# A change to a kernel

A Trainium2 kernel in raw Bass. Each change is traced through the code before it is run; then its result is given, and at the end why.

## The inputs

From the reference program:

~~~python
D_MODEL = 1024
BATCH = 1
SEQ = 512
DEPTH = 1
GRID_W = 64
HEAD_DIM = 64
A_HEADS = D_MODEL // (2 * HEAD_DIM)
A_KV_HEADS = A_HEADS // 4
A_WINDOW = 128
A_BLOCK = 128
B_HEADS = D_MODEL // (2 * HEAD_DIM)
B_KH_MAX = 8
B_KW = 16
D_FF = 4 * D_MODEL
EPS = 1e-6
A_WIDTH = A_HEADS * HEAD_DIM
A_KV_WIDTH = A_KV_HEADS * HEAD_DIM
B_WIDTH = B_HEADS * HEAD_DIM
IN_WIDTH = A_WIDTH + 2 * A_KV_WIDTH + 3 * B_WIDTH + 2 * D_MODEL
DEPTH_2 = 2
N_HEADS = D_MODEL // 128
QK_NOPE_DIM = 64
QK_ROPE_DIM = 32
QK_HEAD_DIM = QK_NOPE_DIM + QK_ROPE_DIM
V_HEAD_DIM = 64
ATTN_WIDTH = N_HEADS * V_HEAD_DIM
Q_LORA_RANK = D_MODEL // 4
KV_LORA_RANK = D_MODEL // 4
ROPE_THETA = 10000.0
Q_BLOCK = 128
FOURIER_WIDTH = D_MODEL // 2
FOURIER_GROUP_DIM = 128
N_FOURIER_GROUPS = FOURIER_WIDTH // FOURIER_GROUP_DIM
N_BRANCHES = 2
NORM_EPS = 1e-6
IN_WIDTH_2 = (Q_LORA_RANK + KV_LORA_RANK + QK_ROPE_DIM + ATTN_WIDTH
            + 2 * FOURIER_WIDTH + N_BRANCHES * D_MODEL)
def setup_inputs(seed=0):
    out = dict(first_inputs(seed))
    for name, value in second_inputs(seed + 1).items():
        if name != "x":
            out[name + "_2"] = value
    return out
def setup_inputs(seed=0):
    import zlib
    import numpy as np
    out = dict(_drawn_inputs(seed))
    spreads = {}
    factors = {'norm_mix': 8.0,
     'b_gate': 8.0,
     'sink': 8.0,
     'rpb': 6.852,
     'norm_mlp': 3.139,
     'norm_final': 2.822,
     'norm_g_2': 4.31,
     'q_latent_g_2': 8.0,
     'kv_latent_g_2': 8.0,
     'w_uq_2': 3.374,
     'q_head_g_2': 8.0,
     'k_head_g_2': 8.0,
     'b_merge_2': 8.0}
    for name, (base, spread) in spreads.items():
        noise = np.random.default_rng([zlib.crc32(name.encode()), seed]).standard_normal(out[name].shape)
        drawn = base * np.exp(spread * noise) if base else spread * noise
        out[name] = __import__('jax').numpy.asarray(drawn.astype(out[name].dtype))
    for name, factor in factors.items():
        out[name] = (out[name] * factor).astype(out[name].dtype)
    return out
~~~

## The kernel

This version passes the check below. Parts that the changes do not touch are left out, as marked.

~~~python
from contextlib import ExitStack
import numpy as np
import concourse.bass as bass
from concourse import mybir
F32 = mybir.dt.float32
F32R = mybir.dt.float32r
ALU = mybir.AluOpType
ACT = mybir.ActivationFunctionType
AX_X = mybir.AxisListType.X
P = 128
SEQ = 512
D = 1024
KT = D // P
TT = SEQ // P
HEADS = 8
HD = 64
HALF = HEADS // 2
# ... lines 18 to 20 left out
QK = 96
NOPE = 64
ROPE = 32
# ... lines 24 to 29 left out
SCOL = 256
GB = 4
# ... lines 32 to 40 left out
B_KEYS = (slice(0, 2), slice(1, 3), slice(2, 4), slice(3, None, -3))
# ... lines 42 to 59 left out
S_A, S_B, S_N2, S_NF, S_L, SL = 2, 34, 66, 68, 69, 36
U_A, U_B, U_L, UL = 0, 32, 64, 32
AHEAD = 3
# ... lines 63 to 69 stand in the diff
X_AT = ((0, 1, 2), (3, 4, 5), (6, 7), ())
PAR_DMAS = 6 + LAYERS * 9
class Num:
    def __init__(self, k, *terms):
        self.k, self.terms = k, tuple(t for t in terms if not isinstance(t[0], int))
        self.k += sum(t[0] * t[1] for t in terms if isinstance(t[0], int))
    def __add__(self, n):
        return Num(self.k + n, *self.terms)
    def __sub__(self, n):
        return self + (-n)
    def __mod__(self, m):
        assert all(per % m == 0 for _, per in self.terms)
        return self.k % m
    def __floordiv__(self, m):
        assert all(per % m == 0 for _, per in self.terms)
        return Num(self.k // m, *((r, per // m) for r, per in self.terms))
    def __mul__(self, m):
        return Num(self.k * m, *((r, per * m) for r, per in self.terms))
    def due(self):
        return self.k > 0
    def value(self):
        v = self.k
        for r, per in self.terms:
            v = r * per + v
        return v
# ... lines 95 to 98 left out
        K = Core()
        K.a, K.out = a, out
# ... lines 101 to 117 left out
def allocate(nc, ctx, K):
# ... lines 119 to 122 left out
    K.lp_all = sb("lp_all", [P, LAYERS, LP_N], F32)
    K.r4 = sb("r4", [P, TT], F32)
    K.v4 = sb("v4", [P, TT], F32)
    K.d4 = sb("d4", [P, TT], F32)
    K.lat_v = sb("lat_v", [P, 2 * TT], F32)
    K.lat_d = sb("lat_d", [P, 2 * TT], F32)
    K.lat_r = sb("lat_r", [P, 2 * TT], F32)
    K.nm = sb("nm", [P, 4], F32)
    raw0 = (nc.sbuf_base + 31) // 32 * 32
    assert raw0 % 2048 == 0
    K.raw = sb("raw", [P, 2, SLAB], F32)
    K.w = sb("w", [P, 2, 2, SLAB], F32R)
    K.x = sb("x", [P, KT, SEQ], F32)
    K.gx = sb("gx", [P, 2, KT, SEQ], F32R)
    K.rstd = sb("rstd", [P, SEQ], F32)
    K.sumsq = sb("sumsq", [P, SEQ], F32)
    K.sq = sb("sq", [P, 2, SEQ], F32)
    K.t = sb("t", [P, 3, SEQ], F32)
    p0 = nc.sbuf_base
# ... lines 142 to 145 left out
    K.ident = sb("ident", [P, P], F32)
    K.ones = sb("ones", [P, P], F32)
    K.rope = sb("rope", [P, TT, ROPE], F32)
    K.head_gain = sb("head_gain", [P, 2, 4], F32)
    K.lp = sb("lp", [P, LP_N], F32)
    K.hs = sb("hs", [P, 2, TT * HEADS], F32)
    K.hd_ = sb("hd_", [P, 2, TT * HEADS], F32)
    K.hr = sb("hr", [P, 2, TT * HEADS], F32)
    K.gains = sb("gains", [P, 4, KT], F32)
    K.norm_all = sb("norm_all", [P, LAYERS + 1, KT], F32)
    K.norm_next = sb("norm_next", [P, KT], F32)
    K.bg = sb("bg", [P, 2 * KT], F32)
    K.sink = sb("sink", [P, HEADS], F32)
    K.den = sb("den", [P, 4], F32)
    K.rden = sb("rden", [P, 4], F32)
    K.prior = sb("prior", [P, TT], F32)
    K.prior2 = sb("prior2", [P, TT], F32)
    K.zeros = sb("zeros", [P, 1], F32)
    K.spare = sb("spare", [P, 1], F32)
    K.unused = sb("unused", [P, 1], F32)
    def at(name, kb, shape, dt, start=None):
        off = (a0 if start is None else start) + kb * 1024
        return nc.alloc_sbuf_tensor_at(name, shape, dt, offset=int(off))
    pt0 = at("pt0", 0, [P, 2, TT, 2, P], F32R, p0)
    K.pt = {"L": [pt0, at("pt1_l", 0, [P, 2, TT, 2, P], F32R, raw0)]}
    K.pt["A"] = K.pt["B"] = [pt0, at("pt1", 0, [P, 2, TT, 2, P], F32R, raw0 + SLAB * 4)]
    K.hsq = at("hsq", 0, [P, 2, HEADS * QK], F32, p0)
    K.sraw = at("sraw", 0, [P, SCOL + SEQ], F32, p0)
    K.outside = at("outside", 6, [P, TAB // P], F32, p0)
    K.rt = at("rt", 6, [P, 2, 2 * P], F32, p0)
    K.qa = at("qa", 0, [P, 2, HALF, SEQ], F32R)
    K.qsa = at("qsa", 0, [P, 2, HALF, SEQ], F32R)
    K.ka = at("ka", 16, [P, 2, SEQ], F32R)
    K.ka1 = at("ka1", 0, [P, 2, SEQ], F32R, raw0)
    K.va = at("va", 20, [P, 2, TT, P], F32R)
    K.qb = at("qb", 24, [P, 2, HALF, SEQ], F32R)
    K.qsb = at("qsb", 24, [P, 2, HALF, SEQ], F32R)
    K.kvb = at("kvb", 40, [P, 2 * 2 * HALF * SEQ], F32R)
    K.kb1 = K.w[:, 0, :, :].rearrange("p h (t s) -> p h t s", t=HALF)
    n = 2 * HALF * SEQ
    K.kb = K.kvb[:, 0:n].rearrange("p (h t s) -> p h t s", h=2, t=HALF)
    K.vb = K.kvb[:, n:2 * n].rearrange("p (h t s) -> p h t s", h=2, t=TT)
    K.big = K.kvb[:, :].rearrange("p (h t s) -> p h t s", h=2, t=KT)
    K.biasa = at("biasa", 74, [P, 2, 3 * P], F32)
    K.biasb = at("biasb", 77, [P, 2, 3, KH * WINDOW], F32)
    K.sig1 = at("sig1", 74, [P, 4, SEQ], F32)
    K.sumsq_f = at("sumsq_f", 0, [P, SEQ], F32)
    K.sq_f = at("sq_f", 2, [P, 2, SEQ], F32)
    K.xin = at("xin", 24, [P, TT, D], F32)
    K.xout = at("xout", 0, [P, TT, D], F32)
    K.v = at("v", 0, [P, 2, TT, SEQ], F32R)
    K.vp = at("vp", 0, [P, TT, HEADS, 2, HD], F32R)
    K.qk = at("qk", 16, [P, 2, TT, HEADS * QK], F32)
    K.ab = at("ab", 40, [P, 2, 2, TT, SCOL], F32R)
    K.qkh = K.ab[:, :, :, :, :].rearrange("p r h t s -> p (r h t s)").rearrange(
        "p (r q h s) -> p r q h s", r=2, q=2, h=2)
    K.u = at("u", 56, [P, 2, 4, SEQ], F32R)
    K.kpe = at("kpe", 78, [P, SEQ], F32)
    K.z = at("z", 72, [P, 4, SEQ], F32)
    K.sw = at("sw", 80, [P, 2, SCOL], F32R)
    K.alt = at("alt", 82, [P, SEQ], F32R)
    K.sig2 = at("sig2", 16, [P, 4, SEQ], F32)
# ... lines 208 to 213 stand in the diff
    K.S = [ctx.enter_context(nc.psum_tensor(f"S{i}", [P, 512], F32)) for i in range(2)]
    K.T = [ctx.enter_context(nc.psum_tensor(f"T{i}", [P, 512], F32)) for i in range(2)]
    K.tabs = [nc.dram_tensor(f"bias_table{i}", (TAB,), F32).ap() for i in range(2)]
    K.rows = nc.dram_tensor("bias_rows", (3 * BLOCK * BIAS_ROWS * WINDOW,), F32).ap()
    K.x_in = [semaphore(f"x_in{i}") for i in range(4)]
    K.qa_in = [semaphore(f"qa_in{i}") for i in range(4)]
    K.qa_used = semaphore("qa_used")
    K.gain_full = semaphore("gain_full")
    K.gain0_ok = semaphore("gain0_ok")
    K.ident_in = semaphore("ident_in")
    K.gain_in = semaphore("gain_in")
    K.par_in = semaphore("par_in")
    K.ones_ok = semaphore("ones_ok")
    K.zero_ok = semaphore("zero_ok")
    K.tab_filled = semaphore("tab_filled")
    K.tab_in = semaphore("tab_in")
    K.w_hi = semaphore("w_hi")
    K.w_lo = semaphore("w_lo")
    K.group_in = semaphore("group_in")
    K.group_hi = semaphore("group_hi")
    K.group_lo = semaphore("group_lo")
    K.fold_ok = semaphore("fold_ok")
    K.va_full = semaphore("va_full")
    K.ka1_in = semaphore("ka1_in")
    K.ka_in = semaphore("ka_in")
    K.kb1_in = semaphore("kb1_in")
    K.kb_in = semaphore("kb_in")
    K.pt_zero = semaphore("pt_zero")
    K.tile_full = semaphore("tile_full")
    K.tile_out = semaphore("tile_out")
    K.split_hi = semaphore("split_hi")
    K.split_lo = semaphore("split_lo")
    K.s_full = semaphore("s_full")
    K.s_taken = semaphore("s_taken")
    K.sq_ok = semaphore("sq_ok")
    K.sum_ok = semaphore("sum_ok")
    K.gx_hi = semaphore("gx_hi")
    K.gx_lo = semaphore("gx_lo")
    K.stat_sqrt = semaphore("stat_sqrt")
    K.prior_ok = semaphore("prior_ok")
    K.prior_diag = semaphore("prior_diag")
    K.prior_full = semaphore("prior_full")
    K.prior_taken = semaphore("prior_taken")
    K.gain_ok = semaphore("gain_ok")
    K.next_ok = semaphore("next_ok")
    K.stat_rec = semaphore("stat_rec")
    K.stat_diag = semaphore("stat_diag")
    K.x_gain = semaphore("x_gain")
    K.x_fin = semaphore("x_fin")
    K.exp_ok = semaphore("exp_ok")
# ... lines 264 to 355 left out
class Heads:
    def __init__(self, K, kind, layer=0):
# ... lines 358 to 364 left out
        self.f0 = Num(F_L + 40, (layer, FL)) if kind == "L" else None
        self.K = K
    def where(self, n):
        h, i = n // TT % HEADS, n % TT
        lo, hi = {"A": (max(0, i - 1), min(TT, i + 2)), "B": B_CHUNKS[i], "L": (0, TT)}[self.at(n)]
        return h // 2, h % 2, i, lo, hi
    def at(self, n):
        return self.kind[n // (HEADS * TT)]
# ... lines 373 to 381 stand in the diff
        return self.u0 // 2 + m + 1
    def last_of(self, n):
        return (n - 6) // TT if n >= 6 and n % TT == 2 else None
    def turned(self, n):
        h = n // TT + 2
        return h if self.kind == "L" and n % TT == TT - 1 and h < HEADS else None
# ... lines 388 to 391 left out
    def first(self, n):
        return 1 if self.at(n) == "A" else 0
# ... lines 394 to 401 left out
def program_sync(nc, sp, K):
# ... lines 403 to 599 left out
    for t in range(TT):
        sp.wait_ge(K.tile_out, g_end + 2 * t + 2)
        sp.dma_start(os_[:, t, :], K.xout[:, t, :]).then_inc(K.out_done, 16)
    sp.wait_ge(K.out_done, 16 * TT)
def program_pool(nc, pool, K):
    nc.gpsimd.memset(K.outside[:, :], MASKED).then_inc(K.zero_ok, 1)
    nc.gpsimd.memset(K.ones[:, :], 1.0).then_inc(K.ones_ok, 1)
    def sums(norm):
        for k in range(1, KT):
# ... lines 609 to 611 left out
            nc.gpsimd.tensor_tensor(K.sumsq[:, :], K.sumsq[:, :], K.sq[:, k % 2, :], ALU.add).then_inc(K.sum_ok, 1)
    def probabilities(A):
        for n in range(A.total):
            _, _, _, lo, hi = A.where(n)
            c = slice(A.first(n), A.first(n) + (hi - lo) * P)
            pool.wait_ge(K.rden_ok, (A.u0 + n + 1).value())
            p = K.t[:, n % 3, c]
            nc.gpsimd.tensor_tensor(p, p, K.rden[:, n % 4:n % 4 + 1].broadcast_to([P, (hi - lo) * P]),
# ... lines 620 to 625 stand in the diff
                clear_a()
            if A.at(n) == "B":
# ... lines 628 to 638 left out
    def scaled_x(k):
        pool.wait_ge(K.prior_taken, 1)
        pool.wait_ge(K.x_gain, k + 1)
        nc.gpsimd.tensor_tensor(K.x[:, k, :], K.x[:, k, :], K.sumsq[:, :], ALU.mult).then_inc(K.x_fin, 1)
    def mixed(sig, h0, g0):
        for m in range(2):
            pool.wait_ge(K.tile_out, (g0 + 4 + 2 * m + 2).value())
# ... lines 646 to 655 left out
    def rotate(l, q, i):
# ... lines 657 to 665 left out
        if r.due():
            pool.wait_ge(K.rope_ok, r.value())
        nc.gpsimd.tensor_tensor(ra, x1, sin, ALU.mult).then_inc(K.rope_ok, 1)
        nc.gpsimd.tensor_tensor(rb, x2, sin, ALU.mult).then_inc(K.rope_ok, 1)
        nc.gpsimd.tensor_tensor(x1, x1, cos, ALU.mult).then_inc(K.rope_ok, 1)
        nc.gpsimd.tensor_tensor(x2, x2, cos, ALU.mult).then_inc(K.rope_ok, 1)
        pool.wait_ge(K.rope_ok, (r + 4).value())
        nc.gpsimd.tensor_tensor(x1, x1, rb, ALU.subtract).then_inc(K.rope_ok, 1)
        nc.gpsimd.tensor_tensor(x2, x2, ra, ALU.add).then_inc(K.rope_ok, 1)
    def key_scaled(l, h):
        if h == 0:
            pool.wait_ge(K.head_scaled, l + 1)
            pool.wait_ge(K.rope_ok, 24 * (l + 1))
        v = K.qk[:, 1, :, h * QK:(h + 1) * QK]
        r = K.hr[:, 1, :].rearrange("p (t h) -> p t h", t=TT)[:, :, h:h + 1]
        nc.gpsimd.tensor_tensor(v, v, r.broadcast_to([P, TT, QK]), ALU.mult).then_inc(K.key_ok, 1)
    def z_summed(l, t):
        for e in range(2):
# ... lines 684 to 691 stand in the diff
        c = slice(i * n, (i + 1) * n)
        if i == 0:
            pool.wait_ge(K.w_hi, (j + 1 + QA_MORE).value())
        if i == TT - 1:
            pool.wait_ge(K.w_lo, (j + QA_MORE).value())
            pool.wait_ge(K.low_ok, (TT - 1) * (l + 1))
        nc.gpsimd.tensor_tensor(K.w[:, s, 1, c], K.raw[:, s, c], K.w[:, s, 0, c].bitcast(F32),
                                ALU.subtract).then_inc(K.w_lo if i == TT - 1 else K.low_ok, 1)
    def silu_f(l, t):
        pool.wait_ge(K.sig_ok, (sig_num(l, t) + 1).value())
        nc.gpsimd.tensor_tensor(K.z[:, t, :], K.z[:, t, :], sig_f(K, t), ALU.mult).then_inc(K.pool_ok, 1)
# ... lines 703 to 716 left out
    for l in range(LAYERS):
        for i, (one, two) in enumerate(((K.sq[:, 0, :], K.sq[:, 1, :]), (K.hsq[:, 0, 0:SEQ], K.hsq[:, 1, 0:SEQ]))):
# ... lines 719 to 723 left out
            rotate(l, q, 1)
        for t in range(4):
# ... lines 726 to 734 stand in the diff
                z_summed(l, HALF - 1)
            pool.wait_ge(K.sig_ok, (sig_num(l, 4 + t) + 1).value())
            nc.gpsimd.tensor_tensor(K.sq[:, t % 2, :], K.sq[:, t % 2, :], K.t[:, t % 3, :],
                                    ALU.mult).then_inc(K.pool_ok, 1)
            pool.wait_ge(K.pool_ok, Num(4 + 2 * t + 1, (l, 12)).value())
            if t in (0, HALF - 1):
                pool.wait_ge(K.z_sum, l * HALF + (HALF - 1 if t == 0 else HALF))
            nc.gpsimd.tensor_tensor(K.t[:, t % 3, :], K.sq[:, t % 2, :], K.z[:, t, :],
                                    ALU.mult).then_inc(K.pool_ok, 1)
# ... lines 744 to 752 left out
def program_act(nc, act, K):
# ... lines 754 to 761 left out
    def load_table(function):
        nc.scalar.activation(K.unused[:, :], K.ident[:, 0:1], function)
# ... lines 764 to 776 left out
    def final_tile(k, ready):
        act.wait_ge(K.tile_out, ready.value())
# ... lines 779 to 785 left out
        nc.scalar.activation(K.gx[:, 0, k, :], K.x[:, k, :], ACT.Copy,
# ... lines 787 to 790 left out
    def hi(dst, src):
        nc.scalar.activation(dst, src, ACT.Copy).then_inc(K.split_hi, 1)
# ... lines 793 to 801 stand in the diff
            width = A.first(n) + (hi_ - lo) * P
            act.wait_ge(K.s_taken, (S + n + 1).value())
            if (U + n - 2).due():
                act.wait_ge(K.trans_full, (U + n - 2).value())
            nc.scalar.activation(K.t[:, n % 3, 0:width], K.sq[:, n % 2, 0:width], ACT.Exp, bias=K.nm[:, n % 4:n % 4 + 1],
                                 scale=-1.0, accum_out=K.den[:, n % 4:n % 4 + 1]).then_inc(K.exp_ok, 1)
        def out_hi(h):
            act.wait_ge(K.pv_done, A.pairs(2 * h + 1).value())
# ... lines 810 to 812 left out
            nc.scalar.activation(A.rows(h, q[r, 0, t, :]), A.in_order(h, K.G[A.g_out(h) % GB][r, :]),
                                 ACT.Copy).then_inc(K.y_hi, 1)
        def half_out(h):
            act.wait_ge(K.pv_done, A.pairs(2 * h + 1).value())
            moved = 2 * 16 * (A.layer * HALF + h // 2)
            if moved:
# ... lines 819 to 834 stand in the diff
                (half_out if A.kind == "L" else out_hi)(A.last_of(n))
            if n + 2 < A.total and (n or meanwhile is None):
                exps(n + 2)
# ... lines 838 to 840 left out
            if A.pairs(m - 2).due():
                act.wait_ge(K.pv_done, A.pairs(m - 2).value())
            nc.scalar.activation(K.pt[A.at(n)][m % 2][:, 0, lo:hi_, e, :],
                                 K.T[(U + n) % 2][:, 0:(hi_ - lo) * P].rearrange("p (k c) -> p k c", c=P),
                                 ACT.Copy).then_inc(K.pt_hi, 1)
# ... lines 846 to 935 left out
    for l in range(LAYERS):
# ... lines 937 to 963 left out
        for i in range(4):
            if i < 2:
                split(j + 6 + i, f + 20 + 2 * i)
            for k in range(2 * i, 2 * i + 2):
                if k == 5:
                    split(j + 9, f + 26, cut=dft_part)
                for n in HEAD_SQUARES[k]:
                    q, t = divmod(n, TT)
                    act.wait_ge(K.tile_out, (g + (4, 12)[q] + 2 * t + 2).value())
# ... lines 973 to 978 left out
                if i < 2:
                    for m in {0: (), TT - 1: (TT - 2, TT - 1)}.get(k, (k - 1,)):
# ... lines 981 to 983 left out
                        hi(K.u[:, 0, m, :], K.sq[:, m % 2, :])
                else:
                    act.wait_ge(K.tile_out, (g + 20 + k + 1).value())
                    act.wait_ge(K.split_lo, (h + 12 + TT).value())
                    sigmoid(sig_f(K, k - 4), K.z[:, k - 4, :])
# ... lines 989 to 1022 stand in the diff
        for i in range(2):
            split(j + 11 + i, f + 56 + 2 * i)
            for t in range(2 * i, 2 * i + 2):
                act.wait_ge(K.pool_ok, Num(4 + 2 * t - 2, (l, 12)).value())
                act.wait_ge(K.tile_out, (g + 64 + t + 1).value())
                sigmoid(K.sq[:, t % 2, :], K.t[:, t % 3, :])
# ... lines 1029 to 1043 left out
def program_vector(nc, dve, K):
# ... lines 1045 to 1057 left out
    def lo_gain(dst, src, gain, hi, done):
        nc.vector.scalar_tensor_tensor(out=dst, in0=src, scalar=gain, in1=hi.bitcast(F32), op0=ALU.mult,
                                       op1=ALU.subtract).then_inc(done, 1)
# ... lines 1061 to 1065 left out
    def psum(g):
        return K.G[g % GB]
    def normed(dst, g, f, scale=1.0, to=("",)):
        full(f)
        places = zip(in_places(to, dst, psum(g)[:, :]), in_places(to, dst, K.rstd[:, :]))
        for (dst, src), (_, rstd) in places:
            if to[0] == "vb":
                part = nc.vector.tensor_tensor(dst, src, rstd, ALU.mult)
# ... lines 1074 to 1102 left out
    def layer_stat(l, s, meanwhile):
# ... lines 1104 to 1111 left out
        nc.vector.tensor_tensor(K.prior2[:, :], K.prior[:, :], K.prior[:, :], ALU.mult).then_inc(K.prior_ok, 1)
        dve.wait_ge(K.s_full, (s + 1).value())
        dve.wait_ge(K.prior_ok, Num(2, (l, 4)).value())
        nc.vector.scalar_tensor_tensor(out=K.v4[:, :], in0=K.S[s % 2][:, 0:TT], scalar=1.0 / D, in1=K.prior2[:, :],
                                       op0=ALU.mult, op1=ALU.mult).then_inc(K.s_taken, 1)
# ... lines 1117 to 1121 left out
        nc.vector.tensor_tensor(K.r4[:, :], K.r4[:, :], K.prior[:, :], ALU.mult).then_inc(K.prior_ok, 1)
        dve.wait_ge(K.prior_ok, Num(4, (l, 4)).value())
        spread(s)
        dve.wait_ge(K.prior_full, 1)
        nc.vector.tensor_copy(K.sumsq[:, :], K.T[1][:, :]).then_inc(K.prior_taken, 1)
# ... lines 1127 to 1135 stand in the diff
            h, kind = n // TT % HEADS, A.at(n)
            t, e, i, b0, b1 = A.where(n)
            c = slice(A.first(n), A.first(n) + (b1 - b0) * P)
            first, scale = 3.0e38, -1.0
            if (U + n - 1).due():
                dve.wait_ge(K.exp_ok, (U + n - 1).value())
            if kind == "A":
# ... lines 1143 to 1146 left out
                first = K.sink[:, head:head + 1]
# ... lines 1148 to 1158 left out
        def rden(n):
            c = slice(n % 4, n % 4 + 1)
            dve.wait_ge(K.exp_ok, (U + n + 1).value())
            nc.vector.reciprocal(K.rden[:, c], K.den[:, c]).then_inc(K.rden_ok, 1)
        def out(h):
# ... lines 1164 to 1168 left out
            nc.vector.tensor_tensor(A.rows(h, q[r, 1, t, :]), A.in_order(h, psum(g)[r, :]),
                                    A.rows(h, q[r, 0, t, :]).bitcast(F32), ALU.subtract).then_inc(K.tile_out, 1)
# ... lines 1171 to 1176 left out
                                    K.pt[A.at(n)][m % 2][:, 0, b0:b1, e, :].bitcast(F32), ALU.subtract).then_inc(K.pt_lo, 1)
        if A.kind == "L":
# ... lines 1179 to 1195 stand in the diff
                scores(n + AHEAD)
            if A.kind != "L" and A.last_of(n) is not None:
                out(A.last_of(n))
            if n + 2 < total:
                rden(n + 2)
            low(n)
        if A.kind != "L":
# ... lines 1203 to 1231 left out
    def in_lo(k):
        _, _, form, to = IN_TILES[k]
        src = K.T[turns(k) % 2][:, :] if form == "turn" else in_src(K, k)
        if form == "q":
            dve.wait_ge(K.split_hi, H_IN + k + 1)
            for high, low, of in in_halves(K, to, src):
                part = nc.vector.tensor_tensor(low, of, high.bitcast(F32), ALU.subtract)
# ... lines 1239 to 1317 left out
    for l in range(LAYERS):
# ... lines 1319 to 1397 left out
        for i in range(4):
# ... lines 1399 to 1402 left out
            for k in range(2 * i, 2 * i + 2):
# ... lines 1404 to 1408 left out
                if k == HEAD_ROOT - 1:
                    dve.wait_ge(K.head_red, Num(2 * TT, (l, 2 * TT)).value())
                    nc.vector.tensor_scalar(K.hs[:, :, :], K.hs[:, :, :], 1.0 / QK, EPS, ALU.mult, ALU.add).then_inc(K.head_v, 1)
# ... lines 1412 to 1428 left out
                if k == HEAD_ROOT:
                    head_roots()
# ... lines 1431 to 1437 stand in the diff
            nc.vector.tensor_copy(y[:, 0::half], of[:, 0:half + 1:half]).then_inc(K.tile_out, 1)
        gi, ab, heads = 28, 0, Heads(K, "L", l)
        for stage, grp in FOURIER:
            if stage == "dim":
# ... lines 1442 to 1448 stand in the diff
                    gi += 1
                if grp >= 2:
# ... lines 1451 to 1466 stand in the diff
        for i in range(2):
            split(j + 11 + i)
# ... lines 1469 to 1493 left out
def program_pe(nc, pe, K):
    def product(bank, pairs, stop_sem):
        for i, (lhs, rhs) in enumerate(pairs):
            mm = nc.tensor.matmul(bank, lhs, rhs, start=(i == 0), stop=(i == len(pairs) - 1))
        if stop_sem is not None:
            mm.then_inc(stop_sem, 1)
    def bank(g):
        if (g - GB + 1).due():
            pe.wait_ge(K.tile_out, (g - GB + 1).value())
        return K.G[g % GB]
    def fm(g, w, x, kts=KT, ready=None):
        b = bank(g)
        for k in range(kts):
            if ready is not None:
                ready(k)
            for i, (p, q) in enumerate(PASSES):
                mm = nc.tensor.matmul(b[:, :], w(p, k), x(q, k), start=(k == i == 0),
                                      stop=(k == kts - 1 and i == len(PASSES) - 1))
        mm.then_inc(K.tile_full, 1)
    def slab_ready(j):
        pe.wait_ge(K.w_lo, (j + 1 + QA_MORE).value())
# ... lines 1515 to 1527 left out
    def stat_sum(norm, s, sums=K.sumsq):
# ... lines 1529 to 1531 left out
        for t in range(TT):
            mm = nc.tensor.matmul(K.S[s % 2][:, t:t + 1], sums[:, t * P:(t + 1) * P], K.ones[:, 0:1],
# ... lines 1534 to 1540 left out
    def turn(A, h):
        pe.wait_ge(K.key_ok, HEADS * A.layer + h + 1)
        for q in range(2):
            b = bank(A.g_qk(h) + q)
            for t in range(TT):
                mm = nc.tensor.transpose(b[0:QK, t * P:(t + 1) * P], K.qk[:, q, t, h * QK:(h + 1) * QK], K.ident[:, :])
            mm.then_inc(K.tile_full, 1)
    def attention(A, meanwhile=None):
        U, S = A.u0, A.s0
        total = A.total
        def scores(n):
            t, e, i, b0, b1 = A.where(n)
            h, kind = n // TT % HEADS, A.at(n)
            r = slice(e * HD, (e + 1) * HD)
            w = (b1 - b0) * P
            qs = slice(i * P, (i + 1) * P)
# ... lines 1557 to 1564 left out
            if kind == "A":
                keys = K.ka if e else K.ka1
                pairs = [(K.qsa[:, e, t, qs], keys[:, q, b0 * P:b1 * P]) for q in range(2)]
            elif kind == "B":
                keys = K.kb if e else K.kb1
                pairs = [(K.qsb[:, e, t, qs], blocks_of(keys[:, q, t, :])[:, B_KEYS[i]]) for q in range(2)]
# ... lines 1571 to 1577 stand in the diff
            product(dst, pairs, K.s_full)
        def transposes(n):
            _, _, _, b0, b1 = A.where(n)
# ... lines 1581 to 1583 left out
            for k in range(b1 - b0):
                c = A.first(n) + k * P
                mm = nc.tensor.transpose(K.T[(U + n) % 2][:, k * P:(k + 1) * P], K.t[:, n % 3, c:c + P], K.ident[:, :])
            mm.then_inc(K.trans_full, 1)
        def values(m):
# ... lines 1589 to 1594 left out
            kind, cleared = A.at(2 * m), m - HEADS * TT // 2
# ... lines 1596 to 1599 left out
            if kind == "L":
                for k in range(TT):
                    for q in range(2):
                        mm = nc.tensor.matmul(out[:, :, :], K.vp[:, k, h, :, :].rearrange("p r c -> p (r c)"),
                                              K.pt[kind][m % 2][:, q, k, :, :], start=(k == q == 0), stop=(k == TT - 1 and q == 1))
                mm.then_inc(K.pv_done, 1)
                return
            for i, k in enumerate(range(a0, b1)):
                for p, q in PASSES:
                    v = {"A": lambda: K.va[:, p, k, :], "B": lambda: K.vb[:, p, (k + m % 2) % TT, t * P:(t + 1) * P]}[kind]()
                    mm = nc.tensor.matmul(out[:, :, :], v, K.pt[kind][m % 2][:, q, k, :, :], start=(i == p == q == 0),
                                          stop=(k == b1 - 1 and (p, q) == PASSES[-1]))
# ... lines 1612 to 1620 stand in the diff
            if n + AHEAD < total:
                scores(n + AHEAD)
            transposes(n)
            if n >= 3 and n % 2 == 1:
                values(n // 2 - 1)
            if A.turned(n + 1) is not None:
                turn(A, A.turned(n + 1))
# ... lines 1628 to 1645 left out
    def x_turned(k):
# ... lines 1647 to 1649 left out
        for t in range(TT):
            mm = nc.tensor.transpose(x_bank(K, k)[:, t * P:(t + 1) * P], K.xin[:, t, k * P:(k + 1) * P], K.ident[:, :])
        mm.then_inc(K.tile_full, 1)
    def qa_part(k, t):
# ... lines 1654 to 1656 left out
        for i, (p, q) in enumerate(PASSES):
            mm = nc.tensor.matmul(K.G[t][:, :], w[:, p, k % HALF, t, :], gx(q, k), start=(k == i == 0),
# ... lines 1659 to 1715 left out
    for l in range(LAYERS):
# ... lines 1717 to 1738 left out
        for i, sums in enumerate((K.sq[:, 0, :], K.hsq[:, 0, 0:SEQ])):
            for t in range(TT):
                mm = nc.tensor.matmul(K.S[(s + 3) % 2][:, i * TT + t:i * TT + t + 1], sums[:, t * P:(t + 1) * P],
                                      K.ones[:, 0:1], start=True, stop=True)
        mm.then_inc(K.s_full, 1)
        pe.wait_ge(K.split_lo, (h + 4).value())
        for i, n in enumerate((HEADS * QK // 2, SEQ)):
            slab_ready(j + 3 + i)
            w = K.w[:, (j + 3 + i) % 2, :, 0:4 * n].rearrange("p h (k c) -> p h k c", k=2)
            for t in range(TT):
                for half in range(2):
                    b = bank(g + 4 + 8 * i + 2 * t + half)
                    pairs = [(K.u[:, p, 2 * i + k, t * P:(t + 1) * P], w[:, q, k, half * n:(half + 1) * n])
# ... lines 1752 to 1754 left out
                    product(b[:, 0:n], pairs, K.tile_full)
            if i == 0:
                for t in range(TT):
                    mm = nc.tensor.transpose(K.T[0][:, t * ROPE:(t + 1) * ROPE], K.kpe[0:ROPE, t * P:(t + 1) * P],
                                             K.ident[0:ROPE, 0:ROPE])
                mm.then_inc(K.kpe_full, 1)
# ... lines 1761 to 1766 stand in the diff
                pe.wait_ge(K.split_lo, (h + 12 + grp + 1).value())
                for half in range(2):
                    b = bank(g + gi)
                    for i, t in enumerate((2 * half, 2 * half + 1)):
                        pairs = [(K.u[:, p, grp, t * P:(t + 1) * P], K.sw[:, q, 0:SCOL]) for p, q in PASSES]
                        product(b[:, i * SCOL:(i + 1) * SCOL], pairs, K.tile_full if i else None)
                    gi += 1
# ... lines 1774 to 1796 stand in the diff
        def branches_ready():
            pe.wait_ge(K.split_lo, (h + 24).value())
# ... lines 1799 to 1803 left out
    for k in range(2 * TT):
        b = bank(g + k)
        pe.wait_ge(K.tile_out, (g if k % 2 else g - KT // 2).value())
        for i in range(KT // 2):
            kt = (k % 2) * (KT // 2) + i
            mm = nc.tensor.transpose(b[:, i * P:(i + 1) * P], K.x[:, kt, (k // 2) * P:(k // 2 + 1) * P], K.ident[:, :])
# ... lines 1810 to 1815 stand in the diff
    return ap.rearrange("p (k n) -> p k n", k=TT)[:, :, 0:SEQ // 2 + 2]
def out_halves(K, t):
# ... lines 1818 to 1820 left out
def fourier_tile(grp, at="dim"):
    n = 28
    for stage, of in FOURIER:
        n += 1 if stage == "seq" else 2
        if (stage, of) == (at, grp):
            return n
# ... lines 1827 to 1863 left out
~~~

## The check

Each version is built for the chip and then run in the instruction-level simulator with its race detector on. The run must end, and the outputs must be finite and agree with the reference within bounds. A version can fail by a data race, a semaphore race, a deadlock, NaN or inf, wrong values, a read of memory that it has not written, or a refusal by the build. The simulator fills memory that was never written with NaN and refuses most reads of bytes that still belong to an earlier tile.

## Change 1, to the kernel above

~~~diff
--- before.py
+++ after.py
@@ -63,7 +63,8 @@
 LP_MERGE, LP_LAT, LP_HEAD = 0, 2 * KT, 2 * KT + 4
 LP_N = LP_HEAD + 2 * QK
 PASSES = ((0, 0), (0, 1), (1, 0))
-FOURIER = (("dim", 0), ("dim", 1), ("seq", 0), ("dim", 2), ("seq", 1), ("dim", 3), ("seq", 2), ("turn", 0), ("seq", 3))
+FOURIER = (("dim", 0), ("dim", 1), ("seq", 0), ("dim", 2), ("seq", 1), ("turn", 0), ("dim", 3), ("seq", 2), ("seq", 3))
+BRANCH_AT = {5: 2, 9: 3}
 HEAD_SQUARES = ((0, 1), (2, 3), (4, 5), (6, 7), (), (), (), ())
 HEAD_ROOT = 4
 SUM_AT = (14, 22, 30)
@@ -208,6 +209,9 @@
     K.m2 = at("m2", 24, [P, 2, KT, SEQ], F32R)
     K.halves = at("halves", 0, [P, 2, SEQ], F32, raw0 + SLAB * 4)
     K.z_low = at("z_low", 4, [P, 2, SEQ], F32, raw0 + SLAB * 4)
+    K.ab_last = at("ab_last", 0, [P, 2, TT, SCOL], F32R, p0)
+    K.odd = at("odd", 0, [P, 2, SEQ // 2], F32, raw0)
+    K.unfolded = at("unfolded", 2, [P, 2, SEQ], F32, raw0)
     K.last_halves = at("last_halves", 24, [P, 2, SEQ], F32)
     K.last_z_low = at("last_z_low", 28, [P, SEQ], F32)
     K.G = [ctx.enter_context(nc.psum_tensor(f"G{i}", [P, 512], F32)) for i in range(GB)]
@@ -373,9 +377,9 @@
     def g_out(self, h):
         return self.g0 + (h if self.kind != "L" else (6 + 3 * h if h < HEADS - 2 else 2 * HEADS + h))
     def g_qk(self, h):
-        return self.g0 + (3 * h - 1 if h < 2 else 4 + 3 * (h - 2))
+        return self.g0 + (6 * h - 4 if h < 2 else 4 + 3 * (h - 2))
     def f_qk(self, h, q):
-        return self.f0 + (2 * h if h else -1) + q + 1
+        return self.f0 + (2 * h if h else -4) + q + 1
     def split(self, h, q):
         return self.qk0 + 2 * h + q + 1
     def pairs(self, m):
@@ -620,6 +624,8 @@
                                     ALU.mult).then_inc(K.probs_ok, 1)
             if A.kind == "L" and n % TT == 1 and n // TT + 2 < HEADS:
                 key_scaled(A.layer, n // TT + 2)
+            if A.kind == "L" and n == 1:
+                fourier_gated(A.layer, TT - 1)
             if A.kind == "L" and n in SUM_AT:
                 z_summed(A.layer, SUM_AT.index(n))
             if A.at(n) == "A" and n == 1:
@@ -684,8 +690,10 @@
             pool.wait_ge(K.z_in[e], 2 * 16 * (l * HALF + t + 1))
         nc.gpsimd.tensor_tensor(K.z[:, t, :], K.z[:, t, :], out_halves(K, t)[1], ALU.add).then_inc(K.z_sum, 1)
     def fourier_gated(l, grp):
+        if grp == 0:
+            pool.wait_ge(K.pool_ok, Num(4, (l, 12)).value())
         pool.wait_ge(K.tile_out, Num(G_L + fourier_tile(grp, "seq"), (l, GL)).value())
-        nc.gpsimd.tensor_tensor(K.z[:, grp, :], K.t[:, (grp + 2) % 3, :], K.z[:, grp, :], ALU.mult).then_inc(K.fz_ok, 1)
+        nc.gpsimd.tensor_tensor(K.z[:, grp, :], K.unfolded[:, grp % 2, :], K.z[:, grp, :], ALU.mult).then_inc(K.fz_ok, 1)
     def slab_low(l, i):
         j = Num(J_L + 10, (l, JL))
         s, n = j % 2, SLAB // TT
@@ -726,9 +734,10 @@
             silu_f(l, t)
             if t % 2:
                 key_scaled(l, t // 2)
-        for grp in range(TT):
+        for grp in range(TT - 1):
             fourier_gated(l, grp)
-            slab_low(l, grp)
+            for i in range(2 * grp, 2 * grp + 2) if grp < 2 else ():
+                slab_low(l, i)
         probabilities(Heads(K, "L", l))
         for t in range(HALF):
             if t == 2:
@@ -793,9 +802,9 @@
     def qk_hi(A, h):
         for q in range(2):
             act.wait_ge(K.tile_full, A.f_qk(h, q).value())
-            nc.scalar.activation(K.qkh[0:QK, h % 2, q, 0, :], K.G[(A.g_qk(h) + q) % GB][0:QK, :], ACT.Copy,
+            nc.scalar.activation(K.qkh[0:QK, 1 - h % 2, q, 0, :], K.G[(A.g_qk(h) + q) % GB][0:QK, :], ACT.Copy,
                                  scale=1.0 if q else K.head_gain[0:QK, 0, A.layer:A.layer + 1]).then_inc(K.qk_hi, 1)
-    def attention(A, meanwhile=None, first=None):
+    def attention(A, meanwhile=None, first=None, branch=None):
         U, S = A.u0, A.s0
         def exps(n):
             _, _, _, lo, hi_ = A.where(n)
@@ -819,16 +828,17 @@
                 act.wait_ge(K.z_in[h % 2], moved)
             nc.scalar.activation(out_halves(K, h // 2)[0][:, h % 2, :], K.G[A.g_out(h) % GB][:, :], ACT.Copy).then_inc(K.tile_out, 1)
         exps(0)
+        exps(1)
         if A.kind == "L":
+            first()
             qk_hi(A, 1)
-        exps(1)
-        if first is not None:
-            first()
         if meanwhile is not None:
             exps(2)
         for n in range(A.total):
             if n == 1 and meanwhile is not None:
                 meanwhile()
+            if A.kind == "L" and n in BRANCH_AT:
+                branch(BRANCH_AT[n])
             if A.turned(n) is not None:
                 qk_hi(A, A.turned(n))
             if A.last_of(n) is not None:
@@ -989,34 +999,38 @@
         def fourier_hi(grp):
             act.wait_ge(K.fz_ok, Num(grp + 1, (l, TT)).value())
             hi(K.u[:, 0, grp, :], K.z[:, grp, :])
+        def odd_part(grp):
+            n = fourier_tile(grp, "seq")
+            act.wait_ge(K.tile_full, (f + n).value())
+            if grp >= 2:
+                act.wait_ge(K.tile_out, (g + fourier_tile(grp - 2, "seq")).value())
+            nc.scalar.activation(K.odd[:, grp % 2, :], K.G[(g + n - 1) % GB][:, SEQ // 2:SEQ],
+                                 ACT.Copy).then_inc(K.fq_ok, 1)
         gi, heads = 28, Heads(K, "L", l)
         for stage, grp in FOURIER:
-            if (stage, grp) == ("seq", 2):
-                load_table(ACT.Exp)
             if (stage, grp) == ("seq", 0):
                 split(j + 10, f + 28)
             if stage == "dim":
+                if grp == TT - 1:
+                    act.wait_ge(K.rope_ok, Num(24, (l, 24)).value())
                 for half in range(2):
                     act.wait_ge(K.tile_full, (f + gi + 1).value())
                     c = ab_columns(half)
-                    nc.scalar.activation(K.ab[:, grp % 2, 0, 2 * half:2 * half + 2, c],
+                    nc.scalar.activation(ab_of(K, grp)[:, 0, 2 * half:2 * half + 2, c],
                                          K.G[(g + gi) % GB][:, :].rearrange("p (t c) -> p t c", t=2)[:, :, c],
                                          ACT.Copy).then_inc(K.ab_hi, 1)
                     gi += 1
+                if grp == 3:
+                    load_table(ACT.Exp)
                 if grp >= 2:
                     fourier_hi(grp - 2)
             elif stage == "turn":
                 qk_hi(heads, grp)
-                fourier_hi(2)
                 gi += 2
-            else:
-                if grp == 0:
-                    act.wait_ge(K.pool_ok, Num(4, (l, 12)).value())
-                act.wait_ge(K.tile_full, (f + gi + 1).value())
-                nc.scalar.activation(K.sq[:, grp % 2, 0:SEQ // 2], K.G[(g + gi) % GB][:, SEQ // 2:SEQ],
-                                     ACT.Copy).then_inc(K.fq_ok, 1)
+            elif grp < TT - 1:
+                odd_part(grp)
                 gi += 1
-        attention(heads, first=lambda: fourier_hi(3))
+        attention(heads, first=lambda: odd_part(TT - 1), branch=fourier_hi)
         def branch_hi(t):
             act.wait_ge(K.pool_ok, Num(4 + 2 * t + 2, (l, 12)).value())
             hi(K.v[:, 0, t, :], K.t[:, t % 3, :])
@@ -1127,9 +1141,9 @@
     def qk_lo(A, h):
         for q in range(2):
             dve.wait_ge(K.qk_hi, A.split(h, q).value())
-            lo_gain(K.qkh[0:QK, h % 2, q, 1, :], psum(A.g_qk(h) + q)[0:QK, :],
-                    1.0 if q else K.head_gain[0:QK, 0, A.layer:A.layer + 1], K.qkh[0:QK, h % 2, q, 0, :], K.tile_out)
-    def attention(A, first=None, second=None, third=None):
+            lo_gain(K.qkh[0:QK, 1 - h % 2, q, 1, :], psum(A.g_qk(h) + q)[0:QK, :],
+                    1.0 if q else K.head_gain[0:QK, 0, A.layer:A.layer + 1], K.qkh[0:QK, 1 - h % 2, q, 0, :], K.tile_out)
+    def attention(A, first=None, second=None, third=None, branch=None):
         U, S = A.u0, A.s0
         total = A.total
         def scores(n):
@@ -1179,17 +1193,21 @@
             dve.wait_ge(K.head_scaled, A.scaled.value())
         for n in range(AHEAD):
             if n == 2 and A.kind == "L":
+                rden(n - 1)
+                second()
                 qk_lo(A, 1)
             scores(n)
-            if n:
+            if n and (n == 1 or A.kind != "L"):
                 rden(n - 1)
             if n == 0 and first is not None:
                 first()
-        if second is not None:
+        if A.kind != "L":
             second()
         for n in range(total):
             if n == 2 and third is not None:
                 third()
+            if A.kind == "L" and n in BRANCH_AT:
+                branch(BRANCH_AT[n])
             if A.turned(n) is not None:
                 qk_lo(A, A.turned(n))
             if n + AHEAD < total:
@@ -1431,7 +1449,9 @@
         def branch_lo(grp):
             lo(K.u[:, 1, grp, :], K.z[:, grp, :], K.u[:, 0, grp, :], h + 16 + grp)
         def unfold(grp, of):
-            y, q, half = K.t[:, (grp + 2) % 3, :], K.sq[:, grp % 2, :], SEQ // 2
+            y, q, half = K.unfolded[:, grp % 2, :], K.odd[:, grp % 2, :], SEQ // 2
+            if grp >= 2:
+                dve.wait_ge(K.fz_ok, Num(grp - 1, (l, TT)).value())
             dve.wait_ge(K.fq_ok, Num(grp + 1, (l, TT)).value())
             nc.vector.tensor_tensor(y[:, 1:half], of[:, 1:half], q[:, 1:half], ALU.add)
             nc.vector.tensor_tensor(y[:, :half:-1], of[:, 1:half], q[:, 1:half], ALU.subtract)
@@ -1442,7 +1462,7 @@
                 for half in range(2):
                     ab += 1
                     c = ab_columns(half)
-                    part = K.ab[:, grp % 2, :, 2 * half:2 * half + 2, c]
+                    part = ab_of(K, grp)[:, :, 2 * half:2 * half + 2, c]
                     dve.wait_ge(K.ab_hi, Num(ab, (l, 8)).value())
                     nc.vector.tensor_tensor(part[:, 1], psum(g + gi)[:, :].rearrange("p (t c) -> p t c", t=2)[:, :, c],
                                             part[:, 0].bitcast(F32), ALU.subtract).then_inc(K.tile_out, 1)
@@ -1451,16 +1471,11 @@
                     branch_lo(grp - 2)
             elif stage == "turn":
                 qk_lo(heads, grp)
-                branch_lo(2)
                 gi += 2
-            else:
-                dve.wait_ge(K.pool_ok, Num(4, (l, 12)).value())
-                if grp == 3:
-                    dve.wait_ge(K.fz_ok, Num(1, (l, TT)).value())
+            elif grp < TT - 1:
                 unfold(grp, psum(g + gi)[:, :])
                 gi += 1
-        dve.wait_ge(K.tile_out, (g + gi).value())
-        attention(heads, second=lambda: branch_lo(3))
+        attention(heads, second=lambda: unfold(TT - 1, psum(g + gi)[:, :]), branch=branch_lo)
         def za_lo(t):
             lo(K.v[:, 1, t, :], K.t[:, t % 3, :], K.v[:, 0, t, :], h + 20 + t)
         dve.wait_ge(K.w_lo, (j + 11 + QA_MORE).value())
@@ -1571,7 +1586,7 @@
             else:
                 if i == 0:
                     pe.wait_ge(K.tile_out, (A.g_qk(h) + 2).value())
-                pairs = [(K.qkh[0:QK, h % 2, 0, p, qs], K.qkh[0:QK, h % 2, 1, q, :]) for p, q in PASSES]
+                pairs = [(K.qkh[0:QK, 1 - h % 2, 0, p, qs], K.qkh[0:QK, 1 - h % 2, 1, q, :]) for p, q in PASSES]
             dst = K.S[(S + n) % 2][:, 0:w]
             if kind == "B":
                 dst = dst.rearrange("p (o r c) -> p o r c", r=KH, c=BLOCK)
@@ -1612,9 +1627,8 @@
             mm.then_inc(K.pv_done, 1)
         scores(0)
         scores(1)
-        if meanwhile is not None:
-            meanwhile(scores)
-        else:
+        meanwhile(scores)
+        if A.kind == "L":
             turn(A, 1)
             scores(2)
         for n in range(total):
@@ -1761,6 +1775,22 @@
         for k in range(8):
             slab_ready(j + 5 + k // 2)
             fm(g + 20 + k, wcol(j + 5 + k // 2, k % 2), gx)
+        def along_sequence(grp, tile):
+            b = bank(tile)
+            pe.wait_ge(K.tile_out, (g + fourier_tile(grp)).value())
+            slab_ready(j + 9)
+            w = K.w[:, (j + 9) % 2, :, :].rearrange("p h (k c) -> p h k c", k=TT)
+            half, ab = SEQ // 2, ab_of(K, grp)
+            last = ab[:, :, TT // 2, 0:P]
+            nc.tensor.matmul(b[:, :], last[:, 0], K.alt[:, :], start=True, stop=False)
+            nc.tensor.matmul(b[:, 0:half + 2], last[:, 1], K.alt[:, 0:half + 2], start=False, stop=False)
+            for t in range(TT):
+                even = t < TT // 2
+                c, dst = (slice(0, half + 2), b[:, 0:half + 2]) if even else (slice(0, half), b[:, half:SEQ])
+                for i, (p, q) in enumerate(PASSES):
+                    mm = nc.tensor.matmul(dst, ab[:, p, t, t // 2 * P:(t // 2 + 1) * P], w[:, q, t, c],
+                                          start=False, stop=(t == TT - 1 and i == len(PASSES) - 1))
+            mm.then_inc(K.tile_full, 1)
         gi, heads = 28, Heads(K, "L", l)
         for stage, grp in FOURIER:
             if stage == "dim":
@@ -1774,23 +1804,10 @@
             elif stage == "turn":
                 turn(heads, grp)
                 gi += 2
-            else:
-                b = bank(g + gi)
-                pe.wait_ge(K.tile_out, (g + fourier_tile(grp)).value())
-                slab_ready(j + 9)
-                w = K.w[:, (j + 9) % 2, :, :].rearrange("p h (k c) -> p h k c", k=TT)
-                half, last = SEQ // 2, K.ab[:, grp % 2, :, TT // 2, 0:P]
-                nc.tensor.matmul(b[:, :], last[:, 0], K.alt[:, :], start=True, stop=False)
-                nc.tensor.matmul(b[:, 0:half + 2], last[:, 1], K.alt[:, 0:half + 2], start=False, stop=False)
-                for t in range(TT):
-                    even = t < TT // 2
-                    c, dst = (slice(0, half + 2), b[:, 0:half + 2]) if even else (slice(0, half), b[:, half:SEQ])
-                    for i, (p, q) in enumerate(PASSES):
-                        mm = nc.tensor.matmul(dst, K.ab[:, grp % 2, p, t, t // 2 * P:(t // 2 + 1) * P], w[:, q, t, c],
-                                              start=False, stop=(t == TT - 1 and i == len(PASSES) - 1))
-                mm.then_inc(K.tile_full, 1)
+            elif grp < TT - 1:
+                along_sequence(grp, g + gi)
                 gi += 1
-        attention(heads)
+        attention(heads, lambda scores: along_sequence(TT - 1, g + gi))
         for k in range(4):
             slab_ready(j + 10 + k // 2)
             fm(g + 64 + k, wcol(j + 10 + k // 2, k % 2), gx)
@@ -1810,6 +1827,8 @@
         mm.then_inc(K.tile_full, 1)
 def ab_columns(half):
     return slice(0, SCOL) if half else slice(0, P)
+def ab_of(K, grp):
+    return K.ab_last if grp == TT - 1 else K.ab[:, grp % 2, :, :, :]
 def whole(ap):
     return ap
 def dft_part(ap):
~~~

### Trace

1. Hunks in order.
- `FOURIER`: turn 0 moves ahead of dim 3; `BRANCH_AT` is new.
- `allocate`: `ab_last` (8 KiB at p0), `odd` (2 KiB at raw0), `unfolded` (4 KiB at raw0+2 KiB).
- `Heads`: `g_qk`, `f_qk` for head 0.
- Pool: `fourier_gated(3)` moves into `probabilities` at n=1; the gate reads `unfolded`; `slab_low` goes two per group.
- ACT: `qkh` slot `1 - h % 2`; prologue order; `odd_part`; `fourier_hi` 2 and 3 at n=5, 9.
- DVE: the same slot, prologue, `unfold`, `ab_of`; waits on `pool_ok` and `tile_out` removed.
- PE: `along_sequence`, slot, prologue; helper `ab_of`.

2. Tile numbers. Dim takes two tiles, seq one, turn two, from 28: dim0 28-29, dim1 30-31, seq0 32, dim2 33-34, seq1 35, turn 36-37, dim3 38-39, seq2 40, seq3 41. The old `3 * h - 1` put head 0 at 39, so g0 is 40 within the layer. The new `6 * h - 4` gives 36 and, for h=1, 42. `f_qk(0, q)` gives 40-4+q+1 = 37, 38; for h=1 it gives 43, 44. All agree. Each engine's `gi` ends at 28+8+3+2 = 41, so the deferred lambdas name tile 41. `fourier_tile(3,"seq")` is 42.

3. `qkh` slots. Each slot covers 2048 words, exactly one `ab` parity. Head 0 now takes slot 1, where group 1 was. `qk_hi(0)` waits `tile_full` 37, and seq1 is count 36 on PE, whose matmuls complete in program order. Dim 3 no longer uses that parity. Head 1 takes slot 0, where group 2 was: its wait is 43, past seq2's 41. ACT, DVE and PE all use `1 - h % 2`; later heads still alternate.

4. `ab_last` shares p0 with `hsq`, `sraw`, `rt` and `outside` (both at p0+6 KiB) and `pt0`. The only writer of `rt` printed is Pool's `rotate`. ACT waits `K.rope_ok, Num(24, (l, 24))`: six increments for each of four rotations is 24, the count `key_scaled` uses too. For `hsq`, DVE waits `head_red` 2*TT at k = HEAD_ROOT-1, ahead of the later tile_out values ACT needs. The preparation from `sraw` is left out; `sw` is already used by dim 0. Next owner: could `pt0` be written before seq3 has read `ab_last`? ACT calls `first()`, hence `odd_part(3)` with `tile_full` 42, before any `pt_hi` of this attention. Closed.

5. `odd` and `unfolded` lie in raw slot 0. Does slot 0 still hold slab j+10, whose raw bytes Pool reads after `unfold(0)`? That needs j's parity, and `J_L` is left out. Weight sizes give an inference: a slab is 128*2048 words. The first block's input projection of 4352 columns is 17 slabs, its two branch projections 4, `w_out` 4, the MLP an even number, so `J_L` comes out odd. The second block's 4128 columns, with the short piece taking one slab, give 17, plus 2 latent, 1 DFT, 4 branch projections and 4 output: 28, even, as `Num.__mod__` requires. Then j+9 is in slot 0 and j+10 in slot 1. This is an inference and remains the main risk.

6. With that parity, the first write to `odd` is `odd_part(0)`, after `tile_full` of seq0. PE issued seq0 behind `slab_ready(j + 9)`, so slab j+9's raw bytes had been read. The load of j+11 into slot 0 is among left-out lines; `pt1_l` already occupies that slot through attention, so the old load had to follow it.

7. Reuse by two. `odd_part(2)` waits tile_out 33, `odd_part(3)` waits 36: the unfolds 0 and 1. `unfold(2)` waits `fz_ok` 1, `unfold(3)` waits 2: the gates that read those slots. `unfold` itself waits `fq_ok` grp+1. Shapes are 256 and 512 words, as before.

8. `pt1_l` covers `odd` and `unfolded`. Its first write is for m=1, n=2. That needs transposes(2), which need Pool's probability 2, issued after `fourier_gated(3)`. Pool instructions are no barrier between cores, but each core does its share in order, and the same partitions are concerned; probability 2 is complete only when every core has passed the gate. The gate waited tile_out 42, so `unfold(3)` had finished reading `odd`. Ordered.

9. Removed `pool_ok` 4 waits on ACT and DVE. Could scores overwrite `sq`, or exps `t`, while silu reads its sigmoid there? Pool now waits `pool_ok` 4 before gate 0, and ACT waits `fz_ok` 1 in `fourier_hi(0)`; DVE waits it in `unfold(2)`. Both precede attention. The removed DVE wait on `(g + gi)` covered unfolds in `sq` and `t`, which are no longer there.

10. Prologue by hand.
- PE: scores 0, 1, seq3, turn 1, scores 2.
- DVE: scores 0, scores 1, rden 0, rden 1, unfold 3, `qk_lo(1)`, scores 2.
- ACT: exps 0, exps 1, `odd_part(3)`, `qk_hi(1)`.

Scores 0 waits tile_out g+38, given by `qk_lo(0)`. `rden(1)` needs exps 1, which needs scores 1; none needs seq3. Seq3's bank 41 wants tile_out 38, and its operands want 40, from dim 3. Bank 42 wants 39, bank 43 wants 40. No cycle. DVE issues tile_out 41, 42, 43, 44 in that order, and ACT's first `half_out` comes only at n=6.

11. Fourier phase and Pool. Gate 0 (tile_out 33), slab_low 0 and 1 (w_hi j+11, from ACT's split at seq0), gate 1 (36), slab_low 2 and 3 (w_lo j+10, the DFT slab, already required by PE), gate 2 (41), probabilities. ACT's `fourier_hi(1)` at dim 3 needs `fz_ok` 2, hence `unfold(1)`, earlier on DVE. Pool at n=1 waits 42, which needs `rden(1)`, seq3, ACT's `odd_part(3)` and `fz_ok` 2 from gate 1. No cycle.

12. Branches at n=5 and 9. `fourier_hi(2)` needs `fz_ok` 3, met before probabilities; `fourier_hi(3)` needs 4, met after Pool n=1. DVE's `branch_lo` waits the matching split_hi at the same n; ACT reaches n=5 with exps(6), whose scores DVE issued at n=3. The split order stays 16 to 19. `z[2]` and `z[3]` receive attention output only after heads 5 and 7, near n=26 and the end, so the splits precede it. `u[2]`, `u[3]` were read by dims that have finished.

13. Other calls. `second()` and `meanwhile(scores)` are now unconditional for the A/B attention; its calls are left out, though the old PE `else` branch ran `turn`, which is for L only. Operands are legal: ACT and DVE read PSUM, Pool reads SBUF only. Copy is filler in every activation set by the Trainium skill, so moving the Exp load ahead is harmless.

14. Nothing found fails. The riskiest new access is `unfolded` in raw slot 0; the parity of j+10 closes its start, and Pool's gate before probability 2 closes its end. The forecast is a pass, with doubt over the unseen slab loads.

Verdict before the run: it passes the check (chance of passing: 80 in 100).

### Result

The version passed the check. It also gave the right result on a Trainium2 chip.

## Why change 1 passed

A near version failed with a data race:

~~~text
RaceCondition: Single-core race (core 0)
READ(z_77) without proper synchronization with prior op WRITE(z_77) which is Pool instruction #146, but this READ is only synchronized with Pool instructions through #145.
Prior Instruction I-937 :  PL TensorTensor wait:S[sig_ok]>=17 out=[dt.float32@z_77_set:[[2048, 128], [1, 512]]] in=[dt.float32@z_77_set:[[2048, 128], [1, 512]], dt.float32@sq_set:[[1024, 128], [1, 512]]] op=AluOpType.mult  update:S[pool_ok]++1
[cut]
~~~

From that version to this one (the hunks that bear on the fault; 9 others are left out):

~~~diff
--- before.py
+++ after.py
@@ -690,4 +691,6 @@
         nc.gpsimd.tensor_tensor(K.z[:, t, :], K.z[:, t, :], out_halves(K, t)[1], ALU.add).then_inc(K.z_sum, 1)
     def fourier_gated(l, grp):
+        if grp == 0:
+            pool.wait_ge(K.pool_ok, Num(4, (l, 12)).value())
         pool.wait_ge(K.tile_out, Num(G_L + fourier_tile(grp, "seq"), (l, GL)).value())
         nc.gpsimd.tensor_tensor(K.z[:, grp, :], K.unfolded[:, grp % 2, :], K.z[:, grp, :], ALU.mult).then_inc(K.fz_ok, 1)
~~~

The place most open to a break was `K.z`. Pool's `silu_f` writes `K.z[:, t, :]`, and Pool's `fourier_gated` later reads it. Both are on one engine, but the checker does not count queue order between these Pool instructions as synchronisation.

The earlier kernel got the order indirectly. ACT waited `pool_ok` 4 before writing `K.sq`, and DVE waited it before `unfold`, so the `tile_out` value the gate awaited already implied the four silu writes. Change 1 moves those outputs to `K.odd` and `K.unfolded` and drops both waits. `fourier_gated` now waits itself when `grp == 0`: `pool.wait_ge(K.pool_ok, Num(4, (l, 12)).value())`. Its later groups follow in Pool's order.

The near version lacks that line. Its message names the write: Pool #146, `z` times `sq`, updating `pool_ok`, which matches `silu_f`. The reader is cut. The repair makes Pool wait on that write's own semaphore just ahead of `fourier_gated(l, 0)`, the first printed read of `z` after the silu writes, and that points to it as the read synchronised only through #145. The rule comes from the message. The Trainium skill likewise says consecutive Pool instructions are not a barrier between cores, though its measured hazard is a read of partitions another core wrote.

The trace in hindsight. Step 9 decided it, and only in part. It cites the right line, "Pool now waits `pool_ok` 4 before gate 0", but to protect `sq` and `t`. The read of `z` after Pool's own write, which the near version broke, was never asked.

Not supported: step 12, "only after heads 5 and 7". `half_out` runs at n=22 for head 4 and n=26 for head 5, and `SUM_AT` adds into `z[2]` at n=30. The DMAs counted by `z_in` are left out; they are counted apart for each half, two for each head, so head 4's part may reach `z[2]` before head 5's. All of this comes after n=9, so the conclusion stands.

Steps 4, 5 and 6 rested on left-out lines: `rotate`'s body, `J_L` and the slab loads. Step 5's parity is an inference from weight sizes, as it says; the simulator pass only suggests that slot 0 was free.

To carry over. When a change moves a result to a new buffer and drops the waits that guarded the old one, list every access those waits also ordered, including a Pool read of what an earlier Pool instruction wrote.
